# A change to a kernel

A Trainium2 kernel in Tile for eight cores. Each change is traced through the code before it is run; then its result is given, and at the end why.

## The inputs

From the reference program:

~~~python
D_MODEL = 1024
BATCH = 1
SEQ = 512
DEPTH = 1
N_META = 16
RET_HEADS = 4
RET_QK_DIM = D_MODEL // RET_HEADS
RET_WIDTH = 2 * D_MODEL
RET_V_DIM = RET_WIDTH // RET_HEADS
RET_CHUNK = 64
GLA_HEADS = 4
GLA_K_DIM = (D_MODEL // 2) // GLA_HEADS
GLA_WIDTH = D_MODEL
GLA_V_DIM = GLA_WIDTH // GLA_HEADS
GLA_GATE_RANK = 16
GLA_GATE_TAU = 16.0
GLA_CHUNK = 16
ROPE_BASE = 10000.0
EPS = 1e-6
IN_SIZES = (RET_HEADS * RET_QK_DIM, RET_HEADS * RET_QK_DIM, RET_WIDTH, RET_WIDTH,
            GLA_HEADS * GLA_K_DIM, GLA_HEADS * GLA_K_DIM, GLA_WIDTH, GLA_WIDTH,
            GLA_GATE_RANK, D_MODEL, D_MODEL)
IN_COLS = sum(IN_SIZES)
kernel_name = "hybrid_retention_gla_gated_merge"
_drawn_inputs = setup_float32
def setup_float32(seed: int = 0) -> dict:
    key = jax.random.key(0)
    ks = jax.random.split(key, 12)
    f = jnp.float32
    gk_dim = GLA_HEADS * GLA_K_DIM
    return {
        "x": jax.random.normal(ks[0], (BATCH, SEQ, D_MODEL), f),
        "meta_tokens": jax.random.normal(ks[1], (N_META, D_MODEL), f),
        "norm_gain": 1.0 + 0.02 * jax.random.normal(ks[2], (DEPTH, D_MODEL), f),
        "w_in": jax.random.normal(ks[3], (DEPTH, D_MODEL, IN_COLS), f) * D_MODEL ** -0.5,
        "w_gate_up": jax.random.normal(ks[4], (DEPTH, GLA_GATE_RANK, gk_dim), f) * GLA_GATE_RANK ** -0.5,
        "b_gate": 0.01 * jax.random.normal(ks[5], (DEPTH, gk_dim), f),
        "ret_norm_gain": 1.0 + 0.02 * jax.random.normal(ks[6], (DEPTH, RET_WIDTH), f),
        "gla_norm_gain": 1.0 + 0.02 * jax.random.normal(ks[7], (DEPTH, GLA_WIDTH), f),
        "w_branch_ret": jax.random.normal(ks[8], (DEPTH, RET_WIDTH, D_MODEL), f) * RET_WIDTH ** -0.5,
        "w_branch_gla": jax.random.normal(ks[9], (DEPTH, GLA_WIDTH, D_MODEL), f) * GLA_WIDTH ** -0.5,
        "w_out": jax.random.normal(ks[10], (DEPTH, D_MODEL, D_MODEL), f) * D_MODEL ** -0.5,
        "final_norm_gain": 1.0 + 0.02 * jax.random.normal(ks[11], (D_MODEL,), f),
    }
def setup_float32(seed=0):
    import zlib
    import numpy as np
    out = dict(_drawn_inputs(seed))
    spreads = {}
    factors = {'norm_gain': 3.193,
     'b_gate': 29.745,
     'ret_norm_gain': 31.427,
     'gla_norm_gain': 32.69,
     'final_norm_gain': 7.984}
    for name, (base, spread) in spreads.items():
        noise = np.random.default_rng([zlib.crc32(name.encode()), seed]).standard_normal(out[name].shape)
        drawn = base * np.exp(spread * noise) if base else spread * noise
        out[name] = __import__('jax').numpy.asarray(drawn.astype(out[name].dtype))
    for name, factor in factors.items():
        out[name] = (out[name] * factor).astype(out[name].dtype)
    return out
def setup_inputs():
    return {k: jnp.asarray(v).astype(jnp.bfloat16) for k, v in setup_float32(0).items()}
~~~

## The kernel

This version passes the check below. Parts that the changes do not touch are left out, as marked.

~~~python
import numpy as np
from concourse import bass, mybir
from concourse.libnrt import PhysicalAddress, TRN2_NUM_CORES_PER_NODE, get_dma_mask_from_physical, logical_to_physical_core_id
from concourse.kernels.custom_comms.operand import DstId, remote_transfer
BF = mybir.dt.bfloat16
F32 = mybir.dt.float32
ACT = mybir.ActivationFunctionType
ALU = mybir.AluOpType
EPS = 1e-6
GROUPS = [list(range(8))]
XR = 96
RW = 512 - XR
SW = 1024
GW = 256 + XR
def input_shard_spec():
    return {}
def rope_tables():
    half = 128
    inv = 10000.0 ** (-np.arange(half, dtype=np.float64) / half)
    pos = np.arange(528, dtype=np.float64)
    ang = inv[:, None] * pos[None, :]
    cs = np.stack([np.cos(ang), np.sin(ang)], axis=1).astype(np.float32)
    dec = np.zeros((4, 128, 10), np.float32)
    for h in range(4):
        lg = np.log1p(-(2.0 ** (-5.0 - h)))
        for t in range(5):
            p = 16.0 + 128 * t + np.arange(128) if t < 4 else np.arange(128) % 32 * 1.0
            dec[h, :, t] = np.exp((p - 264.0) * lg)
            dec[h, :, 5 + t] = np.exp((264.0 - p) * lg) / 16.0
    return cs, dec
def kernel(tc, ins, outs):
    with tc.manual_schedule():
        body(tc, ins, outs)
def body(tc, ins, outs):
    import ml_dtypes
    nc = tc.nc
    out = outs[0]
    x, w_in = ins["x"], ins["w_in"]
    cs_np, dec_np = rope_tables()
    cs_d = nc.inline_tensor(cs_np.astype(ml_dtypes.bfloat16), name="rope_cs")
    dec_d = nc.inline_tensor(dec_np, name="decay_c")
    tri = (np.arange(128)[:, None] <= np.arange(128)[None, :]).astype(np.uint8)
    tri_d = nc.inline_tensor(np.tile(tri, (1, 4)), name="tri_c")
    quad = (np.arange(128)[:, None] % 32 == np.arange(128)[None, :] % 32).astype(np.float32) / 1024.0
    quad_d = nc.inline_tensor(quad, name="quad_c")
    with tc.sbuf_pool(name="const", bufs=1) as const, tc.sbuf_pool(name="main", bufs=1) as main, \
            tc.sbuf_pool(name="w2", bufs=1) as w2p, tc.sbuf_pool(name="pre", bufs=1) as pre, \
            tc.sbuf_pool(name="s2", bufs=1) as S2, tc.sbuf_pool(name="ph1", bufs=2) as B, tc.psum_pool(name="p2a", bufs=1) as P2A:
        xt = main.tile([128, 5, 1024], BF, name="xt")
        gain8 = const.tile([8, 128], BF, name="gain8")
        quadm = const.tile([128, 128], F32, name="quadm")
        w1 = main.tile([128, 8, 512], BF, name="w1")
        def w_src(col, n, k0=0, k1=8):
            return w_in[0, 128 * k0:128 * k1, bass.ds(col, n)].rearrange("(k p) c -> p k c", p=128)
        warm = const.tile([128, 512], BF, name="warm")
        neghalf = const.tile([128, 5], F32, name="neghalf")
        ident = const.tile([128, 128], BF, name="ident")
        ones = const.tile([128, 1], F32, name="ones")
        ss = main.tile([128, 5], F32, name="ss")
        pa = P2A.tile([128, 512], F32, name="pa")
        def warmup(n, w=512, pa=pa):
            for _ in range(n):
                nc.tensor.matmul(pa[:, 0:w], warm[:, 0:128], warm[:, 0:w], start=True, stop=True)
        fr_w = const.tile([128, 1], F32, name="fr_w")
        nc.vector.memset(warm[:], 0.0)
        nc.vector.memset(neghalf[:], -0.5)
        nc.vector.memset(ones[:], 1.0)
        nc.vector.memset(ss[:], 1.0)
        nc.vector.memset(xt[0:32, 4, :], 0.0)
        nc.gpsimd.memset(ident[:], 1.0)
        nc.gpsimd.affine_select(ident[:], ident[:], pattern=[[1, 128]], compare_op=ALU.is_equal, fill=0.0, base=0, channel_multiplier=-1)
        warmup(17, 256)
        nc.sync.dma_start(out=xt[:, 0, :], in_=x[0, 0:128, :])
        nc.scalar.dma_start(out=xt[:, 1, :], in_=x[0, 128:256, :])
        nc.scalar.dma_start(out=gain8[:], in_=ins["norm_gain"][0, :].rearrange("(k p) -> k p", p=128))
        nc.scalar.activation(fr_w[:], neghalf[:, 0:1], ACT.Square)
        pid = nc.partition_id()
        col1 = nc.s_assert_within(pid * 512 + (pid // 4) * 5136 + 2048, 2048, 2048 + 7 * 512 + 5136)
        nc.sync.dma_start(out=w1[:, 0:4, :], in_=w_src(col1, 512, 0, 4))
        nc.sync.dma_start(out=w1[:, 4:8, :], in_=w_src(col1, 512, 4, 8))
        trim = const.tile([128, 128], BF, name="trim")
        gainT = const.tile([128, 8], F32, name="gainT")
        nc.scalar.dma_start(out=xt[:, 2, :], in_=x[0, 256:384, :])
        nc.scalar.dma_start(out=xt[:, 3, :], in_=x[0, 384:512, :])
        nc.scalar.dma_start(out=xt[0:16, 4, :], in_=ins["meta_tokens"][:, :])
        nc.scalar.dma_start(out=quadm[:], in_=quad_d[:, :])
        hg = pid % 4
        wlr = const.tile([128, 8, 16], BF, name="wlr")
        wup = const.tile([16, 128], BF, name="wup")
        bg16 = const.tile([128, 1], BF, name="bg16")
        nbg = const.tile([128, 1], F32, name="nbg")
        tri_t = const.tile([128, 4, 128], mybir.dt.uint8, name="tri_t")
        dec = const.tile([128, 10], F32, name="dec")
        hg = nc.s_assert_within(hg, 0, 3)
        KS = 5
        uTa = main.tile([128, KS, 512], BF, name="uTa")
        uTb = main.tile([128, 8 - KS, 512], BF, name="uTb")
        uMa = main.tile([128, KS, 32], BF, name="uMa")
        uMb = main.tile([128, 8 - KS, 32], BF, name="uMb")
        def U(k, c0=0, c1=512):
            return uTa[:, k, c0:c1] if k < KS else uTb[:, k - KS, c0:c1]
        def UM(k, n=32):
            return uMa[:, k, 0:n] if k < KS else uMb[:, k - KS, 0:n]
        stage = main.tile([128, 4, SW], BF, name="stage")
        recv = main.tile([64, 8, SW], BF, name="recv")
        allf = [main.tile([128, 8, 256], BF, name=f"allf{i}") for i in range(2)]
        flag = main.tile([128, 16], BF, name="flag")
        flags = main.tile([128, 8, 16], BF, name="flags")
        nc.gpsimd.memset(flag[:], 1.0)
        w2 = main.tile([128, 8, max(RW, GW)], BF, name="w2")
        v5 = main.tile([128, 5, 512], BF, name="v5")
        S5 = main.tile([128, 5, 512], BF, name="S5")
        G4 = xt[:, 0:4, 0:512]
        hgain = main.tile([128, 512], BF, name="hgain")
        wr = w2p.tile([128, 16, 1024], BF, name="wr")
        wg2 = w2p.tile([128, 8, 1024], BF, name="wg2")
        wo = w2p.tile([128, 8, 1024], BF, name="wo")
        xres = [main.tile([128, 256], BF, name=f"xres{i}") for i in range(2)]
        fgain = main.tile([128, 256], BF, name="fgain")
        R = main.tile([128, 5], F32, name="R")
        R2 = main.tile([128, 5], F32, name="R2")
        Rh = main.tile([128, 5], F32, name="Rh")
        Rs = main.tile([128, 4], F32, name="Rs")
        Rd = main.tile([128, 4], F32, name="Rd")
        nRd = main.tile([128, 1], F32, name="nRd")
        Rd2 = main.tile([128, 4], F32, name="Rd2")
        def xpose(P, t):
            n = 128 if t < 4 else 32
            if t < 4:
                pta = P.tile([128, KS, 128], BF, name="ps")
                ptb = P.tile([128, 8 - KS, 128], BF, name="ps") if t < 3 else P2A.tile([128, 8 - KS, 128], BF, name="pt3")
            else:
                pt = P2A.tile([128, 8, 32], BF, name="pt0")
                pta, ptb = pt[:, 0:KS, :], pt[:, KS:8, :]
            for k in range(8):
                nc.tensor.transpose((pta[:, k, 0:n] if k < KS else ptb[:, k - KS, 0:n]), xt[0:n, t, k * 128:k * 128 + 128], ident[0:n, 0:n])
            da, db = (uTa[:, :, 128 * t:128 * t + 128], uTb[:, :, 128 * t:128 * t + 128]) if t < 4 else (uMa[:], uMb[:])
            nc.vector.tensor_tensor(da, pta[:, 0:KS, 0:n], gainT[:, 0:KS].unsqueeze(2).to_broadcast([128, KS, n]), ALU.mult)
            for k in range(KS, 8):
                nc.scalar.mul(db[:, k - KS, :], ptb[:, k - KS, 0:n], gainT[:, k:k + 1])
        def sumsq(t):
            n = 128 if t < 4 else 32
            if t in (0, 2):
                sq = pre.tile([128, 1024], BF, name="sqd")
                nc.vector.tensor_tensor_reduce(sq[:n], xt[:n, t, :], xt[:n, t, :], 1.0 / 1024, 0.0, ALU.mult, ALU.add, ss[:n, t:t + 1])
            else:
                sq = pre.tile([128, 1024], BF, name="sqa")
                nc.scalar.activation(sq[:n], xt[:n, t, :], ACT.Square, scale=1.0 / 32, accum_out=ss[:n, t:t + 1])
        def rstd_a(a, b):
            nc.vector.tensor_scalar(R[:, a:b], ss[:, a:b], EPS, None, ALU.add)
            nc.gpsimd.tensor_tensor(R[:, a:b], R[:, a:b], neghalf[:, a:b], ALU.pow)
        def rstd_b(a, b):
            nc.vector.tensor_tensor(R2[:, a:b], R[:, a:b], R[:, a:b], ALU.mult)
        def load_k(dst, name, a, b):
            nc.sync.dma_start(out=dst[:, a:b, :], in_=ins[name][0, 128 * a:128 * b, :].rearrange("(k p) c -> p k c", p=128))
        def load_phase2():
            nc.sync.dma_start(out=fgain[:], in_=ins["final_norm_gain"][:].rearrange("(g f) -> g f", g=4).unsqueeze(1).to_broadcast([4, 32, 256]))
            for X in range(2):
                src = x[0, 256 * X:256 * X + 256, :].rearrange("(l c) (g f) -> c g l f", c=8, g=4)[bass.ds(pid, 1)]
                nc.sync.dma_start(out=xres[X][:], in_=src.rearrange("o g l f -> (o g) l f"))
            load_k(wg2, "w_branch_gla", 0, 4)
            load_k(wg2, "w_branch_gla", 4, 8)
            for q in range(3):
                load_k(wr, "w_branch_ret", 4 * q, 4 * q + 4)
            load_k(wr, "w_branch_ret", 12, 16)
        def load_wo(q):
            nc.sync.dma_start(out=wo[:, 2 * q:2 * q + 2, :], in_=ins["w_out"][0, 256 * q:256 * q + 256, :].rearrange("(k p) c -> p k c", p=128))
        def proj512(P, ts, w, mid=None):
            pss = [P.tile([128, 512], F32, name="ps") for t in ts]
            for hf in range(2):
                for i, (ps, t) in enumerate(zip(pss, ts)):
                    for k in range(4 * hf, 4 * hf + 4):
                        nc.tensor.matmul(ps[:], U(k, 128 * t, 128 * t + 128), w[:, k, :], start=k == 0, stop=k == 7, skip_group_check=True)
                if hf == 0 and mid is not None:
                    mid()
            return pss
        def proj_first(P, w, early):
            pss = [P.tile([128, 512], F32, name="ps") for t in range(2)]
            def half(t, hf):
                for k in range(4 * hf, 4 * hf + 4):
                    nc.tensor.matmul(pss[t][:], U(k, 128 * t, 128 * t + 128), w[:, k, :], start=k == 0, stop=k == 7, skip_group_check=True)
# ... lines 182 to 198 left out
        def ret_g(P, B, t):
            ps = P.tile([128, 512], F32, name="ps")
            for k in range(8):
                nc.tensor.matmul(ps[:, 0:RW], U(k, 128 * t, 128 * t + 128), w2[:, k, 0:RW], start=k == 0, stop=k == 7)
            sg = B.tile([128, RW], BF, name="sg")
            nc.scalar.activation(sg[:], ps[:, 0:RW], ACT.Silu, scale=R[:, t:t + 1])
            (nc.vector if t < 3 else nc.gpsimd).tensor_tensor(G4[:, t, 0:RW], sg[:], hgain[:, 0:RW], ALU.mult)
        def av_mm(P, t):
            ps = P.tile([128, 512], F32, name="ps") if t < 3 else P2A.tile([128, 512], F32, name="pt3")
            for J in range(t + 1):
                nc.tensor.matmul(ps[:], S5[:, J, 128 * t:128 * t + 128], v5[:, J, :], start=J == 0, stop=False)
            nc.tensor.matmul(ps[:], S5[:, 4, 128 * t:128 * t + 128], v5[:, 4, :], start=False, stop=True)
            return ps
        def av_stat(B, t, ps):
            st = B.tile([128, 6], F32, name="st")
            mv = B.tile([128, 2], F32, name="mv")
            rs = B.tile([128, 1], F32, name="rs")
            nc.vector.bn_stats(st[:], ps[:])
            nc.vector.bn_aggr(mv[:], st[:])
            nc.vector.tensor_scalar(rs[:], mv[:, 1:2], Rd2[:, t:t + 1], EPS, ALU.mult, ALU.add)
            nc.gpsimd.tensor_tensor(rs[:], rs[:], neghalf[:, 0:1], ALU.pow)
            return mv, rs
        def ret_av(P, B, t):
            ps = av_mm(P, t)
            mv, rs = av_stat(B, t, ps)
            av_out(B, t, ps, mv, rs)
        def av_out(B, t, ps, mv, rs):
            on = B.tile([128, 512], BF, name="on")
            nc.vector.scalar_tensor_tensor(on[:], ps[:], mv[:, 0:1], G4[:, t, :], ALU.subtract, ALU.mult)
            nc.vector.tensor_scalar(stage[:, t, 0:512], on[:], rs[:], Rd[:, t:t + 1], ALU.mult, ALU.mult)
        def ret_av01(P, B):
            ps0 = av_mm(P, 0)
            mv0, rs0 = av_stat(B, 0, ps0)
            nc.gpsimd.tensor_tensor(rs0[:], rs0[:], nRd[:], ALU.mult)
            tc0 = B.tile([128, 512], BF, name="on")
            nc.scalar.activation(tc0[:], ps0[:], ACT.Identity, scale=-1.0, bias=mv0[:, 0:1])
            ps1 = av_mm(P, 1)
            mv1, rs1 = av_stat(B, 1, ps1)
            nc.vector.tensor_tensor(tc0[:], tc0[:], G4[:, 0, :], ALU.mult)
            nc.scalar.mul(stage[:, 0, 0:512], tc0[:], rs0[:])
            av_out(B, 1, ps1, mv1, rs1)
        def gla_m(P, B, ts):
            for ps, t in zip(proj512(P, ts, w1), ts):
                gla_me(B, t, ps)
        def gla_me(B, t, ps):
            if True:
                tm = B.tile([128, 512], BF, name="tm")
                nc.scalar.activation(tm[:], ps[:], ACT.Tanh, scale=Rh[:, t:t + 1])
                nc.vector.tensor_scalar(stage[:, t, 512:1024], tm[:], 0.5, 0.5, ALU.mult, ALU.add)
        def gla_gp(P, t):
            ps = P.tile([128, 512], F32, name="ps")
            for k in range(8):
                nc.tensor.matmul(ps[:, 0:GW], U(k, 128 * t, 128 * t + 128), w2[:, k, 0:GW], start=k == 0, stop=k == 7)
            return ps
        def gla_ge(B, t, ps):
            sg = B.tile([128, 256], BF, name="sg")
            nc.scalar.activation(sg[:, 0:256], ps[:, 0:256], ACT.Silu, scale=R[:, t:t + 1])
            nc.vector.tensor_tensor(G4[:, t, 0:256], sg[:, 0:256], hgain[:, 0:256], ALU.mult)
            nc.scalar.activation(stage[:, t, 256:GW], ps[:, 256:GW], ACT.Silu, scale=R[:, t:t + 1])
        gvv = v5[:, :, 0:256]
        Sd = S5[:, 0, :].rearrange("p (a b) -> p a b", a=4)
        S256 = S5[:, 1, 0:256].rearrange("p (a b) -> p a b", a=2)
        S512 = S5[:, 2, :].rearrange("p (a b) -> p a b", a=2)
        Sm = S5[:, 3, :]
        def gla_av(P, B, t):
            terms = [(Sd[:, t, :], gvv[:, t, :])]
            if t % 2 == 1:
                terms.append((S256[:, t // 2, :], gvv[:, t - 1, :]))
            if t >= 2:
                for J in range(2):
                    terms.append((S512[:, J, 128 * (t - 2):128 * (t - 2) + 128], gvv[:, J, :]))
            terms.append((Sm[:, 128 * t:128 * t + 128], gvv[:, 4, :]))
            ps = P.tile([128, 512], F32, name="ps") if t < 3 else P2A.tile([128, 512], F32, name="pt3")
            for i, (a, b) in enumerate(terms):
                nc.tensor.matmul(ps[:, 0:256], a, b, start=i == 0, stop=i == len(terms) - 1)
            junk = B.tile([128, 256], BF, name="junk")
            so = B.tile([128, 1], F32, name="so")
            nc.scalar.activation(junk[:], ps[:, 0:256], ACT.Square, scale=Rs[:, t:t + 1], accum_out=so[:])
            og = B.tile([128, 256], BF, name="og")
            nc.vector.tensor_scalar(so[:], so[:], EPS, None, ALU.add)
            nc.gpsimd.tensor_tensor(so[:], so[:], neghalf[:, 0:1], ALU.pow)
            nc.vector.tensor_tensor(og[:], ps[:, 0:256], G4[:, t, 0:256], ALU.mult)
            nc.vector.tensor_scalar(stage[:, t, 0:256], og[:], so[:], R[:, t:t + 1], ALU.mult, ALU.mult)
        def meta_v(ps, w, n):
            for kk in range(2):
                for j in range(4):
                    nc.tensor.matmul(ps[32 * j:32 * j + 32, 0:n], UM(2 * j + kk), w[:, 2 * j + kk, 0:n],
                                     start=kk == 0, stop=kk == 1, skip_group_check=True)
        with tc.collective(replica_groups=GROUPS, shared_outs=[recv[:], allf[0][:], allf[1][:], flags[:]], sems=4) as cc:
            def a2a(t, c0, c1):
                cc.remote_dma_broadcast_einops(recv[16 * t:16 * t + 16, :, c0:c1], stage[:, t, c0:c1],
                                               remote_sem=cc.sems[t // 2], rearrange="R (r S) f -> S r R f")
            def a2a_early(t, n=512):
                a2a(t, 512, 512 + n)
            def a2a_late(t):
                a2a(t, 0, 512)
            def a2a_wait(X):
                cc.wait_inc(cc.sems[X], 64, acquire=[recv[32 * X:32 * X + 32]])
            def prologue(P, pa):
                pgn = P.tile([128, 8], BF, name="ps")
                nc.tensor.transpose(pgn[:], gain8[:], ident[0:8, 0:8])
                nc.vector.tensor_copy(gainT[:], pgn[:])
                xpose(P, 0)
                warmup(2, pa=pa)
                xpose(P, 1)
                warmup(2, pa=pa)
                sumsq(0)
                sumsq(1)
                nc.gpsimd.memset(trim[:], 1.0)
                nc.gpsimd.affine_select(trim[:], trim[:], pattern=[[1, 128]], compare_op=ALU.is_ge, fill=0.0, base=0, channel_multiplier=-1)
            fins = [S2.tile([128, 256], BF, name=f"fin{X}") for X in range(2)]
            def rxv(X):
                return recv[32 * X:32 * X + 32]
            def gate_mul(X, eng):
                rx = rxv(X)
                eng.tensor_tensor(rx[:, 0:4, RW:512], rx[:, 0:4, RW:512], rx[:, 4:8, 256:GW], ALU.mult)
            def phase2(P2):
                SRC = [(4 + j // 2, j % 2) for j in range(8)] + [(hh, b) for hh in range(4) for b in range(4)]
                WK = [("g", j) for j in range(8)] + [("r", k) for k in range(16)]
                gts = [S2.tile([128, 2, 256], BF, name=f"gt{X}") for X in range(2)]
                oTs = [S2.tile([128, 24, 32], BF, name=f"oT{X}") for X in range(2)]
                ptp = {(0, 8): (P2A, "pt0"), (8, 16): (P2A, "pa"), (16, 24): (P2, "pt2")}
                pbr = [P2.tile([128, 256], F32, name=f"pb{X}") for X in range(2)]
                pbg = {}
                epst = S2.tile([128, 1], F32, name="epst")
                dum2 = S2.tile([128, 1], F32, name="dum2")
                nc.gpsimd.memset(epst[:], EPS)
                def gate(X):
                    pg = P2.tile([128, 2, 256], F32, name="po")
                    idx = ident[32 * X:32 * X + 32, 32 * X:32 * X + 32]
                    for i in range(2):
                        for cg in range(4):
                            nc.tensor.matmul(pg[32 * cg:32 * cg + 32, i, :], idx, rxv(X)[:, 4 + cg // 2 + 2 * i, 512 + 256 * (cg % 2):768 + 256 * (cg % 2)],
                                             start=True, stop=True, skip_group_check=True)
                    nc.scalar.copy(gts[X][:], pg[:])
                def trans(X, a, b, eng):
                    idx = ident[32 * X:32 * X + 32, 32 * X:32 * X + 32]
                    pool, nm = ptp[(a, b)]
                    pt = pool.tile([128, b - a, 32], BF, name=nm)
                    for j in range(a, b):
                        s, blk = SRC[j]
                        nc.tensor.transpose(pt[:, j - a, :], rxv(X)[:, s, 128 * blk:128 * blk + 128], idx)
                    if eng is nc.scalar:
                        eng.copy(oTs[X][:, a:b, :], pt[:])
                    else:
                        eng.tensor_copy(oTs[X][:, a:b, :], pt[:])
                def branch(X, a, b):
                    if a == 0:
                        pbg[X] = P2.tile([128, 256], F32, name="pbg")
                    for j in range(a, b):
                        kind, k = WK[j]
                        w, dst = (wg2, pbg[X]) if kind == "g" else (wr, pbr[X])
                        first, last = j in (0, 8), j in (7, 23)
                        for cg in range(4):
                            nc.tensor.matmul(dst[32 * cg:32 * cg + 32, :], oTs[X][:, j, :], w[:, k, 256 * cg:256 * cg + 256],
                                             start=first, stop=last, skip_group_check=True)
                def merge_g(X):
                    mm = S2.tile([128, 2, 256], BF, name=f"mm{X}")
                    nc.vector.tensor_tensor(mm[:, 1, :], pbg[X][:], gts[X][:, 1, :], ALU.mult)
                    return mm
                def merge_mul(X, mm):
                    for q in range(2):
                        c = slice(128 * q, 128 * q + 128)
                        nc.vector.tensor_tensor(mm[:, 0, c], pbr[X][:, c], gts[X][:, 0, c], ALU.mult)
                def merge_t(X, mm):
                    mT = S2.tile([128, 2, 128], BF, name=f"mT{X}")
                    pt = [P2A.tile([128, 128], F32, name="pt3"), P2A.tile([128, 128], F32, name="pt0")]
                    for q in range(2):
                        for i in (1, 0):
                            nc.tensor.matmul(pt[q][:], mm[:, i, 128 * q:128 * q + 128], ident[:], start=i == 1, stop=i == 0, skip_group_check=True)
                    nc.scalar.copy(mT[:, 0, :], pt[0][:])
                    nc.vector.tensor_copy(mT[:, 1, :], pt[1][:])
                    return mT
                def resid(X):
                    po = P2.tile([128, 256], F32, name="po" if X == 0 else "pbg")
                    nc.tensor.matmul(po[:], ident[:], xres[X][:], start=True, stop=False, skip_group_check=True)
                    return po
                def merge_b(mT, po, ks):
                    for k in ks:
                        for cg in range(4):
                            nc.tensor.matmul(po[32 * cg:32 * cg + 32, :], mT[:, k % 2, 32 * (k // 2):32 * (k // 2) + 32], wo[:, k, 256 * cg:256 * cg + 256],
                                             start=False, stop=k == 7, skip_group_check=True)
                def merge_sq(X, po):
                    hh = S2.tile([128, 256], BF, name="hh")
                    fs = S2.tile([128, 1], F32, name=f"fs{X}")
                    nc.scalar.activation(hh[:], po[:], ACT.Square, accum_out=fs[:])
                    hg_ = S2.tile([128, 256], F32, name=f"hg{X}")
                    nc.vector.tensor_tensor(hg_[:], po[:], fgain[:], ALU.mult)
                    return fs, hg_
                def rnorm(X, fs):
                    pf = P2.tile([128, 1], F32, name="pt2")
                    nc.tensor.matmul(pf[:], quadm[:], fs[:], start=True, stop=True)
                    fr = S2.tile([128, 1], F32, name=f"fr{X}")
                    nc.scalar.activation(fr[:], pf[:], ACT.Sqrt, bias=epst[:])
                    return fr
                def final(X, hg_, fr):
                    nc.vector.reciprocal(fr[:], fr[:])
                    fin = fins[X]
                    nc.vector.tensor_scalar(fin[:], hg_[:], fr[:], None, ALU.mult)
# ... lines 398 to 428 left out
                merge_b(mT1, po1, (1, 3, 5, 7))
                fs1, hg1 = merge_sq(1, po1)
                fr1 = rnorm(1, fs1)
                final(1, hg1, fr1)
            def send():
                node = TRN2_NUM_CORES_PER_NODE
                for arm in tc.SwitchCoreId([mybir.EngineType.Pool], n=2 * node):
                    base = arm.logical - arm.logical % 8
                    ph = [logical_to_physical_core_id((base + r) % node, arm.node_id_4, trn_type="TRN2") for r in range(8)]
                    rank = arm.logical % 8
                    assert ph[rank] == arm.pa.phys
                    masks = [get_dma_mask_from_physical(p, ph[0]) for p in ph]
                    dst = PhysicalAddress.from_phys(ph[0])
                    inc = sum(bin(m).count("1") for m in masks)
                    def put(sem, src, to):
                        cc.remote_dma_fused([remote_transfer(
                            dst_ids=[DstId(rid=dst.rid, pnc=dst.pnc)], dma_engine_mask=masks[rank],
                            remote_sem=cc.sems[sem].sem, src=src, dst=to)])
                    put(2, flag[:], flags[:, rank, :])
                    for X in range(2):
                        put(2 + X, fins[X][:], allf[X][:, rank, :])
                    if rank == 0:
                        cc.wait_inc(cc.sems[2], 2 * inc, acquire=[allf[0][:], flags[:]])
                        cc.wait_inc(cc.sems[3], inc, acquire=[allf[1][:]])
            def store(X):
                with tc.If(pid == 0):
                    for g2 in range(2):
                        eng = nc.sync if g2 == 0 else nc.scalar
                        eng.dma_start(out=out[0, 256 * X:256 * X + 256, 512 * g2:512 * g2 + 512].rearrange("(l c) (g f) -> g l c f", c=8, g=2),
                                      in_=allf[X][64 * g2:64 * g2 + 64, :, :])
            with tc.If(pid < 4) as cmp:
                with tc.psum_pool(name="rP", bufs=5) as P:
                    h = nc.s_assert_within(pid, 0, 3)
                    with tc.sbuf_pool(name="ra", bufs=1) as A:
                        wk = A.tile([128, 8, 256], BF, name="wk")
                        nc.sync.dma_start(out=wk[:], in_=w_src(1024 + h * 256, 256))
                        wq = A.tile([128, 8, 256], BF, name="wq")
                        nc.sync.dma_start(out=wq[:], in_=w_src(h * 256, 256))
                        nc.sync.dma_start(out=dec[:], in_=dec_d[bass.ds(hg, 1), :, :].rearrange("o p a -> (o p) a"))
                        tk = A.tile([128, 2, 528], BF, name="tk")
                        nc.sync.dma_start(out=tk[:], in_=cs_d[:, :, :])
                        nc.sync.dma_start(out=w2[:, :, 0:256], in_=w_src(4096 + h * 512, 256))
                        nc.sync.dma_start(out=w2[:, :, 256:RW], in_=w_src(4096 + h * 512 + 256, RW - 256))
                        nc.sync.dma_start(out=hgain[:], in_=ins["ret_norm_gain"][0:1, bass.ds(h * 512, 512)].to_broadcast([128, 512]))
                        load_phase2()
                        pw = P2A.tile([128, 512], F32, name="pa")
                        prologue(P, pw)
                        kTm = A.tile([128, 2, 4, 32], BF, name="kTm")
                        nc.gpsimd.memset(kTm[:], 0.0)
                        vs = A.tile([128, 5], F32, name="vs")
                        pv = proj_first(P, w1, False)
                        rstd_b(0, 2)
                        nc.vector.tensor_tensor(vs[:, 0:2], R2[:, 0:2], dec[:, 5:7], ALU.mult)
                        nc.vector.tensor_scalar(v5[:, 0, :], pv[0][:], vs[:, 0:1], None, ALU.mult)
                        nc.scalar.mul(v5[:, 1, :], pv[1][:], vs[:, 1:2])
                        rstd_a(2, 5)
                        rstd_b(2, 5)
                        nc.vector.tensor_tensor(vs[:, 2:4], R2[:, 2:4], dec[:, 7:9], ALU.mult)
                        pv = proj512(P, (2, 3), w1)
                        nc.vector.tensor_scalar(v5[:, 2, :], pv[0][:], vs[:, 2:3], None, ALU.mult)
                        nc.scalar.mul(v5[:, 3, :], pv[1][:], vs[:, 3:4])
                        psm = P2A.tile([128, 512], F32, name="pt3")
                        meta_v(psm, w1, 512)
                        nc.vector.tensor_tensor(Rd[:], R[:, 0:4], dec[:, 0:4], ALU.mult)
                        nc.vector.tensor_tensor(Rd2[:], Rd[:], Rd[:], ALU.mult)
                        nc.vector.tensor_scalar(nRd[:], Rd[:, 0:1], -1.0, None, ALU.mult)
                        for t in range(4):
                            nc.gpsimd.tensor_copy(G4[:, t, RW:512], hgain[:, RW:512])
                        nc.gpsimd.memset(stage[:, :, 512:544], 0.0)
                        for t in range(4):
                            a2a_early(t, 32)
                        kT = A.tile([128, 2, 528], BF, name="kT")
                        qT = A.tile([128, 2, 512], BF, name="qT")
                        for (w, dst, tab, meta) in ((wk, kT, tk, True), (wq, qT, tk[:, :, 16:528], False)):
                            n = 528 if meta else 512
                            raw = A.tile([128, 2, 528], BF, name="raw%d" % meta)
                            for half in range(2):
                                if meta and half == 1:
                                    pm = P2A.tile([128, 32], F32, name="pa")
                                    nc.tensor.matmul(pm[:, 0:1], quadm[0:32, :], R2[0:32, 4:5], start=True, stop=True)
                                    nc.vector.tensor_scalar(vs[:, 4:5], pm[:, 0:1], 1024.0, dec[:, 9:10], ALU.mult, ALU.mult)
                                    nc.vector.tensor_scalar(v5[:, 4, :], psm[:], vs[:, 4:5], None, ALU.mult)
                                ps = P.tile([128, 512], F32, name="ps")
                                for k in range(8):
                                    nc.tensor.matmul(ps[:], w[:, k, half * 128:half * 128 + 128], U(k), start=k == 0, stop=k == 7)
                                nc.scalar.copy(raw[:, half, n - 512:n], ps[:])
                                if meta:
                                    pm = P2A.tile([128, 32], F32, name="pt0")
# ... lines 517 to 519 left out
                            mc = A.tile([128, 2, 528], BF, name="mc%d" % meta)
                            ms = A.tile([128, 2, 528], BF, name="ms%d" % meta)
# ... lines 522 to 529 left out
                        def scores(J):
                            n = 512 - 128 * J
                            ps = P.tile([128, 512], F32, name="ps")
                            for half in range(2):
                                nc.tensor.matmul(ps[:, 0:n], kT[:, half, 16 + 128 * J:144 + 128 * J], qT[:, half, 128 * J:512], start=half == 0, stop=half == 1)
                            nc.vector.tensor_tensor(S5[:, J, 128 * J:128 * J + 128], ps[:, 0:128], trim[:], ALU.mult)
                            if J < 3:
                                nc.scalar.copy(S5[:, J, 128 * J + 128:512], ps[:, 128:n])
                        ps = P.tile([128, 512], F32, name="ps")
                        for half in range(2):
                            nc.tensor.matmul(ps[:], kTm[:, half].rearrange("p a b -> p (a b)"), qT[:, half, :], start=half == 0, stop=half == 1)
                        nc.scalar.copy(S5[:, 4, :], ps[:])
                        scores(0)
                        scores(1)
                        scores(2)
                        ret_av01(P, B)
                        scores(3)
                        a2a_late(0)
                        a2a_late(1)
                        nc.gpsimd.memset(wo[0:1, 0, 0:1], 0.0)
                        load_wo(0)
                        ret_g(P, B, 2)
                        ret_av(P, B, 2)
                        a2a_late(2)
                        nc.gpsimd.memset(wo[0:1, 2, 0:1], 0.0)
                        load_wo(1)
                        ret_g(P, B, 3)
                with tc.psum_pool(name="rP2", bufs=1) as P2:
                    a2a_wait(0)
                    gate_mul(0, nc.vector)
                    ret_av(None, B, 3)
                    a2a_late(3)
                    nc.gpsimd.memset(wo[0:1, 4, 0:1], 0.0)
                    load_wo(2)
                    load_wo(3)
                    phase2(P2)
            with cmp.Else():
                with tc.psum_pool(name="gP", bufs=5) as P:
                    g = nc.s_assert_within(pid, 4, 7) - 4
                    with tc.sbuf_pool(name="ga", bufs=1) as A, tc.sbuf_pool(name="gb", bufs=2) as C:
                        nc.gpsimd.dma_start(out=tri_t[:], in_=tri_d[:, :].rearrange("p (a b) -> p a b", a=4))
                        nc.sync.dma_start(out=wlr[:], in_=w_in[0, :, 9216:9232].rearrange("(k p) c -> p k c", p=128))
                        wgk = A.tile([128, 8, 128], BF, name="wgk")
                        nc.sync.dma_start(out=wgk[:], in_=w_src(6656 + g * 128, 128))
                        nc.sync.dma_start(out=bg16[:], in_=ins["b_gate"][0:1, bass.ds(hg * 128, 128)].rearrange("o p -> p o"))
                        nc.sync.dma_start(out=wup[:], in_=ins["w_gate_up"][0, :, bass.ds(hg * 128, 128)])
                        wgq = A.tile([128, 8, 128], BF, name="wgq")
                        nc.sync.dma_start(out=wgq[:], in_=w_src(6144 + g * 128, 128))
                        wgv = A.tile([128, 8, 256], BF, name="wgv")
                        nc.sync.dma_start(out=wgv[:], in_=w_src(7168 + g * 256, 256))
                        nc.sync.dma_start(out=w2[:, :, 0:256], in_=w_src(8192 + g * 256, 256))
                        nc.sync.dma_start(out=w2[:, :, 256:GW], in_=w_src(4096 + RW + g * 512, XR))
                        nc.sync.dma_start(out=hgain[:, 0:256], in_=ins["gla_norm_gain"][0:1, bass.ds(g * 256, 256)].to_broadcast([128, 256]))
                        load_phase2()
                        pw = P2A.tile([128, 512], F32, name="pa")
                        prologue(P, pw)
                        kmr = A.tile([128, 4, 32], BF, name="kmr")
                        nc.gpsimd.memset(kmr[:], 0.0)
                        nc.gpsimd.memset(Sd, 0.0)
                        psS = pw[:].rearrange("p (a b) -> p a b", a=4)
                        pv = proj_first(P, w1, True)
                        nc.vector.tensor_scalar(Rh[:, 0:2], R[:, 0:2], 0.5, None, ALU.mult)
                        rstd_b(0, 5)
                        tms = []
                        for t in range(2):
                            tm = B.tile([128, 512], BF, name="tm")
                            nc.scalar.activation(tm[:], pv[t][:], ACT.Tanh, scale=Rh[:, t:t + 1])
                            tms.append(tm)
                        nc.vector.tensor_scalar(nbg[:], bg16[:], -1.0, None, ALU.mult)
                        nc.vector.tensor_scalar(Rh[:, 2:4], R[:, 2:4], 0.5, None, ALU.mult)
                        nc.vector.tensor_scalar(Rs[:], R[:, 0:4], 1.0 / 16, None, ALU.mult)
                        dumm = A.tile([128, 1], F32, name="dumm")
                        nc.scalar.activation(dumm[:], neghalf[:, 0:1], ACT.Softplus)
                        pl = P.tile([128, 5, 16], F32, name="ps")
                        for t in range(5):
                            for k in range(8):
                                lhs = U(k, 128 * t, 128 * t + 128) if t < 4 else UM(k)
                                n = 128 if t < 4 else 32
                                nc.tensor.matmul(pl[0:n, t, :], lhs, wlr[:, k, :], start=k == 0, stop=k == 7, skip_group_check=True)
                        gln = A.tile([128, 5, 16], BF, name="gln")
                        nc.vector.tensor_tensor(gln[:, 0:4, :], pl[:, 0:4, :], R[:, 0:4].unsqueeze(2).to_broadcast([128, 4, 16]), ALU.mult)
                        nc.vector.tensor_scalar(gln[0:32, 4, :], pl[0:32, 4, :], R[0:32, 4:5], None, ALU.mult)
                        gq = A.tile([128, 512], BF, name="gq")
                        gk = A.tile([128, 528], BF, name="gk")
                        pk = P.tile([128, 512], F32, name="ps")
                        for k in range(8):
                            nc.tensor.matmul(pk[:], wgk[:, k, :], U(k), start=k == 0, stop=k == 7)
                        pgl = P.tile([16, 544], BF, name="ps")
                        for t in range(4):
                            nc.tensor.transpose(pgl[:, 16 + 128 * t:144 + 128 * t], gln[:, t, :], ident[:])
                        nc.tensor.transpose(pgl[:, 0:16], gln[0:16, 4, :], ident[0:16, 0:16])
                        glrT = A.tile([16, 528], BF, name="glrT")
                        nc.vector.tensor_copy(glrT[:], pgl[:, 0:528])
                        pm = P2A.tile([128, 32], F32, name="pt0")
                        for k in range(8):
                            nc.tensor.matmul(pm[:, 0:16], wgk[:, k, :], UM(k, 16), start=k == 0, stop=k == 7)
                        nc.tensor.matmul(pm[:, 16:17], quadm[0:32, :], R2[0:32, 4:5], start=True, stop=True)
                        pq = P2A.tile([128, 512], F32, name="pt3")
                        for k in range(4):
                            nc.tensor.matmul(pq[:], wgq[:, k, :], U(k), start=k == 0, stop=False, skip_group_check=True)
                        R2m = A.tile([128, 1], F32, name="R2m")
# ... lines 631 to 638 left out
                        sp = A.tile([128, 528], F32, name="sp")
                        psz = P.tile([128, 512], F32, name="ps")
                        nc.tensor.matmul(psz[:], wup[:], glrT[:, 16:528], start=True, stop=True)
                        pm = P2A.tile([128, 32], F32, name="pt0")
# ... lines 643 to 649 left out
                        cum = A.tile([128, 528], F32, name="cum")
                        nc.vector.tensor_tensor_scan(cum[:], ones[:].to_broadcast([128, 528]), sp[:], 0.0, ALU.mult, ALU.add)
                        pc = A.tile([128, 2, 4], F32, name="pc")
                        cx = cum[:, 16:528]
                        gkx = gk[:, 16:528]
                        ql = {L: A.tile([128, 512], BF, name=f"ql{L}") for L in (32, 64, 128, 256, 512)}
                        kl = {L: A.tile([128, 512], BF, name=f"kl{L}") for L in (32, 64, 128, 256, 512)}
                        qm = A.tile([128, 512], BF, name="qm")
                        km = A.tile([128, 16], BF, name="km")
                        def level_sub(L, full):
                            nb_ = 512 // L
                            d = C.tile([128, 512], F32, name="d")
# ... lines 662 to 665 left out
                            e = C.tile([128, 512], BF, name="e")
                            f = C.tile([128, 512], BF, name="f")
# ... lines 668 to 673 left out
                            def mults():
                                nc.vector.tensor_tensor(v3(ql[L][:])[:, :, qs], v3(e[:])[:, :, qs], v3(gq[:])[:, :, qs], ALU.mult)
                                nc.vector.tensor_tensor(v3(kl[L][:])[:, :, ks], v3(f[:])[:, :, ks], v3(gkx)[:, :, ks], ALU.mult)
                            return mults
                        def level_big():
# ... lines 679 to 682 left out
                            e5 = A.tile([128, 512], BF, name="e5")
                            e2 = A.tile([128, 512], BF, name="e2")
                            em = A.tile([128, 528], BF, name="em")
# ... lines 686 to 693 left out
                            def mults():
                                v2 = lambda a: a.rearrange("p (n r) -> p n r", r=256)
                                nc.vector.tensor_tensor(v2(ql[256][:])[:, :, 128:256], v2(e2[:])[:, :, 128:256], v2(gq[:])[:, :, 128:256], ALU.mult)
                                nc.vector.tensor_tensor(v2(kl[256][:])[:, :, 0:128], v2(e2[:])[:, :, 0:128], v2(gkx)[:, :, 0:128], ALU.mult)
                                nc.vector.tensor_tensor(qm[:], em[:, 16:528], gq[:], ALU.mult)
                                nc.vector.tensor_tensor(km[:], em[:, 0:16], gk[:, 0:16], ALU.mult)
                                nc.vector.tensor_copy(kmr[:, :, 0:16], km[:].unsqueeze(1).to_broadcast([128, 4, 16]))
                                nc.vector.tensor_tensor(ql[512][:, 256:512], e5[:, 256:512], gq[:, 256:512], ALU.mult)
                                nc.vector.tensor_tensor(kl[512][:, 0:256], e5[:, 0:256], gkx[:, 0:256], ALU.mult)
                            return mults
                        def gvproj(t, ev):
                            ps = P.tile([128, 512], F32, name="ps")
                            if t < 4:
                                for k in range(8):
                                    nc.tensor.matmul(ps[:, 0:256], U(k, 128 * t, 128 * t + 128), wgv[:, k, :], start=k == 0, stop=k == 7)
                            else:
                                meta_v(ps, wgv, 256)
                            sc = R2[:, t:t + 1] if t < 4 else R2m[:]
                            if ev == 0:
                                nc.vector.tensor_scalar(gvv[:, t, :], ps[:, 0:256], sc, None, ALU.mult)
                            else:
                                nc.scalar.mul(gvv[:, t, :], ps[:, 0:256], sc)
                        gvproj(0, 1)
                        m32 = level_sub(32, True)
                        gvproj(1, 0)
                        m64 = level_sub(64, False)
                        gvproj(2, 0)
                        m32()
                        gvproj(3, 0)
                        m128 = level_sub(128, False)
                        gvproj(4, 0)
                        m64()
                        for t in range(4):
                            for b in range(4):
                                c = 128 * t + 32 * b
                                nc.tensor.matmul(psS[32 * b:32 * b + 32, t, 32 * b:32 * b + 32], kl[32][:, c:c + 32], ql[32][:, c:c + 32], start=True, stop=True, skip_group_check=True)
                        mbig = level_big()
                        m128()
                        pg = [gla_gp(P, 0), gla_gp(P, 1)]
                        for L in (64, 128):
                            hf = L // 2
                            for t in range(4):
                                for b in range(128 // L):
                                    c = 128 * t + L * b
                                    nc.tensor.matmul(psS[L * b:L * b + hf, t, L * b + hf:L * b + L], kl[L][:, c:c + hf], ql[L][:, c + hf:c + L], start=True, stop=True, skip_group_check=True)
                        mbig()
                        nc.vector.copy_predicated(Sd, tri_t[:], psS)
                        nc.scalar.activation(dumm[:], neghalf[:, 0:1], ACT.Silu)
                        gla_ge(B, 0, pg[0])
                        gla_ge(B, 1, pg[1])
                        pm2 = proj512(P, (2,), w1)
                        gla_me(B, 2, pm2[0])
                        ps = P2A.tile([128, 512], F32, name="pt3")
                        nc.tensor.matmul(ps[:], kmr[:].rearrange("p a b -> p (a b)"), qm[:], start=True, stop=True)
                        nc.vector.tensor_copy(Sm, ps[:])
                        ps = P.tile([128, 512], F32, name="ps")
                        for m in range(2):
                            nc.tensor.matmul(ps[:, 256 * m:256 * m + 256], kl[512][:, 128 * m:128 * m + 128], ql[512][:, 256:512], start=True, stop=True, skip_group_check=True)
                        nc.scalar.copy(S5[:, 2, :], ps[:])
                        ps = P2A.tile([128, 256], F32, name="pt0")
                        for m in range(2):
                            nc.tensor.matmul(ps[:, 128 * m:128 * m + 128], kl[256][:, 256 * m:256 * m + 128], ql[256][:, 256 * m + 128:256 * m + 256], start=True, stop=True, skip_group_check=True)
                        nc.vector.tensor_copy(S5[:, 1, 0:256], ps[:, 0:256])
                        pm3 = proj512(P, (3,), w1)
                        gla_av(P, B, 0)
                        gla_av(P, B, 1)
                        a2a_late(0)
                        a2a_late(1)
                        nc.gpsimd.memset(wo[0:1, 0, 0:1], 0.0)
                        load_wo(0)
                        gla_me(B, 3, pm3[0])
                        a2a_early(2)
                        a2a_early(3)
                        gla_ge(B, 2, gla_gp(P, 2))
                        gla_av(P, B, 2)
                        a2a_late(2)
                        nc.gpsimd.memset(wo[0:1, 2, 0:1], 0.0)
                        load_wo(1)
                        gla_ge(B, 3, gla_gp(P, 3))
                with tc.psum_pool(name="gP2", bufs=1) as P2:
                    a2a_wait(0)
                    gate_mul(0, nc.vector)
                    gla_av(None, B, 3)
                    a2a_late(3)
                    nc.gpsimd.memset(wo[0:1, 4, 0:1], 0.0)
                    load_wo(2)
                    load_wo(3)
                    phase2(P2)
            send()
            store(0)
            store(1)
~~~

## The check

Each version is built for the chip and then run in the instruction-level simulator with its race detector on. The run must end, and the outputs must be finite and agree with the reference within bounds. A version can fail by a data race, a semaphore race, a deadlock, NaN or inf, wrong values, a read of memory that it has not written, or a refusal by the build. The simulator fills memory that was never written with NaN and refuses most reads of bytes that still belong to an earlier tile. Tile gives a tile its slot at its first write; tiles of one tag take their slots in the order in which the code first writes them, while other ready work may be reordered; a deadlock over slots is found when the kernel is built.

## Change 1, to the kernel above

~~~diff
--- before.py
+++ after.py
@@ -8,7 +8,7 @@
 ALU = mybir.AluOpType
 EPS = 1e-6
 GROUPS = [list(range(8))]
-XR = 96
+XR = 144
 RW = 512 - XR
 SW = 1024
 GW = 256 + XR
@@ -83,7 +83,6 @@
         nc.scalar.dma_start(out=xt[:, 2, :], in_=x[0, 256:384, :])
         nc.scalar.dma_start(out=xt[:, 3, :], in_=x[0, 384:512, :])
         nc.scalar.dma_start(out=xt[0:16, 4, :], in_=ins["meta_tokens"][:, :])
-        nc.scalar.dma_start(out=quadm[:], in_=quad_d[:, :])
         hg = pid % 4
         wlr = const.tile([128, 8, 16], BF, name="wlr")
         wup = const.tile([16, 128], BF, name="wup")
@@ -294,14 +293,14 @@
                 a2a(t, 0, 512)
             def a2a_wait(X):
                 cc.wait_inc(cc.sems[X], 64, acquire=[recv[32 * X:32 * X + 32]])
-            def prologue(P, pa):
+            def prologue(P, pa, n1, n2):
                 pgn = P.tile([128, 8], BF, name="ps")
                 nc.tensor.transpose(pgn[:], gain8[:], ident[0:8, 0:8])
                 nc.vector.tensor_copy(gainT[:], pgn[:])
                 xpose(P, 0)
-                warmup(2, pa=pa)
+                warmup(n1, pa=pa)
                 xpose(P, 1)
-                warmup(2, pa=pa)
+                warmup(n2, pa=pa)
                 sumsq(0)
                 sumsq(1)
                 nc.gpsimd.memset(trim[:], 1.0)
@@ -465,6 +464,7 @@
                         wq = A.tile([128, 8, 256], BF, name="wq")
                         nc.sync.dma_start(out=wq[:], in_=w_src(h * 256, 256))
                         nc.sync.dma_start(out=dec[:], in_=dec_d[bass.ds(hg, 1), :, :].rearrange("o p a -> (o p) a"))
+                        nc.sync.dma_start(out=quadm[:], in_=quad_d[:, :])
                         tk = A.tile([128, 2, 528], BF, name="tk")
                         nc.sync.dma_start(out=tk[:], in_=cs_d[:, :, :])
                         nc.sync.dma_start(out=w2[:, :, 0:256], in_=w_src(4096 + h * 512, 256))
@@ -472,7 +472,7 @@
                         nc.sync.dma_start(out=hgain[:], in_=ins["ret_norm_gain"][0:1, bass.ds(h * 512, 512)].to_broadcast([128, 512]))
                         load_phase2()
                         pw = P2A.tile([128, 512], F32, name="pa")
-                        prologue(P, pw)
+                        prologue(P, pw, 2, 2)
                         kTm = A.tile([128, 2, 4, 32], BF, name="kTm")
                         nc.gpsimd.memset(kTm[:], 0.0)
                         vs = A.tile([128, 5], F32, name="vs")
@@ -575,6 +575,7 @@
                         nc.sync.dma_start(out=wup[:], in_=ins["w_gate_up"][0, :, bass.ds(hg * 128, 128)])
                         wgq = A.tile([128, 8, 128], BF, name="wgq")
                         nc.sync.dma_start(out=wgq[:], in_=w_src(6144 + g * 128, 128))
+                        nc.sync.dma_start(out=quadm[:], in_=quad_d[:, :])
                         wgv = A.tile([128, 8, 256], BF, name="wgv")
                         nc.sync.dma_start(out=wgv[:], in_=w_src(7168 + g * 256, 256))
                         nc.sync.dma_start(out=w2[:, :, 0:256], in_=w_src(8192 + g * 256, 256))
@@ -582,7 +583,7 @@
                         nc.sync.dma_start(out=hgain[:, 0:256], in_=ins["gla_norm_gain"][0:1, bass.ds(g * 256, 256)].to_broadcast([128, 256]))
                         load_phase2()
                         pw = P2A.tile([128, 512], F32, name="pa")
-                        prologue(P, pw)
+                        prologue(P, pw, 0, 1)
                         kmr = A.tile([128, 4, 32], BF, name="kmr")
                         nc.gpsimd.memset(kmr[:], 0.0)
                         nc.gpsimd.memset(Sd, 0.0)
@@ -742,7 +743,6 @@
                         gla_ge(B, 0, pg[0])
                         gla_ge(B, 1, pg[1])
                         pm2 = proj512(P, (2,), w1)
-                        gla_me(B, 2, pm2[0])
                         ps = P2A.tile([128, 512], F32, name="pt3")
                         nc.tensor.matmul(ps[:], kmr[:].rearrange("p a b -> p (a b)"), qm[:], start=True, stop=True)
                         nc.vector.tensor_copy(Sm, ps[:])
@@ -754,6 +754,7 @@
                         for m in range(2):
                             nc.tensor.matmul(ps[:, 128 * m:128 * m + 128], kl[256][:, 256 * m:256 * m + 128], ql[256][:, 256 * m + 128:256 * m + 256], start=True, stop=True, skip_group_check=True)
                         nc.vector.tensor_copy(S5[:, 1, 0:256], ps[:, 0:256])
+                        gla_me(B, 2, pm2[0])
                         pm3 = proj512(P, (3,), w1)
                         gla_av(P, B, 0)
                         gla_av(P, B, 1)
~~~

### Trace

1. The diff, in order.
- `XR = 96` becomes 144: RW 416 to 368, GW 352 to 400. This touches the widths of `w2`, the `sg` tag, the `G4` slices, stage columns 256:GW and `gate_mul`.
- The load of `quadm` leaves the scalar queue ahead of the branch.
- `prologue` gains `n1, n2`, the counts of its two warm-ups on the `pa` tile passed in.
- Retention arm: `quadm` is loaded on sync after `dec`; the call is `prologue(P, pw, 2, 2)`.
- GLA arm: `quadm` is loaded on sync after `wgq`; the call is `prologue(P, pw, 0, 1)`.
- GLA arm: `gla_me(B, 2, pm2[0])` moves from before the `Sm` product to after the S256 copy. Tags: `ps` (5 slots) and `tm` (2 slots).

2. XR, weight columns. Retention loads `w2[:, :, 0:256]` from 4096 + h*512, then `w2[:, :, 256:RW]` with `RW - 256` = 112 columns, from 4352 + h*512. Together they cover the head's gate columns 0..367. GLA loads `w2[:, :, 256:GW]`, 144 wide, from `w_src(4096 + RW + g * 512, XR)`. For g = 0 that is 4464..4607; for g = 1, 4976..5119; for g = 3, 6000..6143. The head's gate region is 512 wide and ends at 4096 + 2048 = 6144. So 368 + 144 = 512, with no gap or overlap, and destination width 400 - 256 equals 144.

3. Space. `w2` has max(RW, GW) columns: 416 before, max(368, 400) = 400 now, so 8 * 400 * 2 = 6400 bytes per partition against 6656. The `sg` tile in `ret_g` shrinks from 416 to 368 columns. Nothing printed grows, so no total is needed.

4. Matmul widths. `gla_gp` writes `ps[:, 0:GW]` = 400 fp32 = 1600 bytes, within the 2 KiB bank to which the Trainium skill limits a matmul output. `ret_g` writes 368 columns, 1472 bytes. Both read `w2[:, k, 0:400]` or `w2[:, k, 0:368]`, exactly the ranges loaded in step 2. Closed.

5. Are all columns of `G4` on a retention core written under the new split? `ret_g` writes `G4[:, t, 0:RW]` = 0:368, and `nc.gpsimd.tensor_copy(G4[:, t, RW:512], hgain[:, RW:512])` writes 368:512 for t = 0..3. `av_out` reads all 512. The calls of `ret_g` for t = 0 and 1 are not printed; for t = 2 and 3 they precede `ret_av`. Both writers follow RW, and both operands of the copy are SBUF, legal for GpSimd. No hole opens.

6. Does the exchange carry the extra columns? GLA writes `stage[:, t, 256:GW]` = 256:400 from `ps[:, 256:GW]`; `gla_av` writes 0:256; `gla_me` writes 512:1024. `a2a_late` sends 0:512, so 256:400 travels in the late part, after `gla_ge` for each t: t = 0 and 1 before `gla_av(0)`, t = 2 before `a2a_late(2)`, t = 3 before `a2a_late(3)`. The receiver forms `rx[:, 0:4, RW:512]` times `rx[:, 4:8, 256:GW]`: 144 columns on each side. Sources 0..3 are the heads, 4..7 the matching g, so column 368 + i of head h meets gate column 368 + i of that head. Values are right.

7. What of stage columns 400:512 on GLA cores, sent but written by no printed line? Before, the set was 352:512; now it is a strict subset. One question is who reads the received copies. `trans` takes sources 4..7 only at blocks 0 and 1, columns 0:256; `gate` reads 512:1024; `gate_mul` reads up to 400. None reads 400:512 of a GLA source, and the change creates no new unwritten byte. The second `gate_mul` call is in the left-out part of `phase2`; its ranges come from the same function.

8. Semaphore counts. `a2a` increments `cc.sems[t // 2]` once per transfer, whatever its width. The transfer ranges are fixed constants (0:512, 512:1024, and 512:544 from retention). None depends on XR, so the wait of 64 meets the same increments.

9. `quadm`: who writes it before each read? Retention reads it in `nc.tensor.matmul(pm[:, 0:1], quadm[0:32, :], ...)`, long after the sync load in that arm. GLA reads it at `pm[:, 16:17]`, after its own sync load. `rnorm` inside `phase2` reads it in both arms. Nothing outside the arms reads it: `send` and `store` use `flag`, `flags`, `fins` and `allf`. Each core runs one arm and gets one load under the same name. The source is the full 128 by 128 F32 table and no cast occurs, so the HWDGE rule on casts is kept. The matmul waits on the DMA through Tile's dependence on the tile.

10. Does a first write inside an arm suit a tile declared outside? `quadm` has its own name in the bufs=1 pool `const`, so no other tile rotates through its slot. No tile waits for its release before the kernel ends. A slot wait therefore cannot arise from the later first write.

11. Does GLA's `warmup(0)` leave part of `pw` unwritten? `range(0)` issues nothing after `xpose(P, 0)`, then `warmup(1, pa=pw)` writes `pa[:, 0:512]` with `warm` of zeros: 128 partitions by 512 columns, `start=True`. `psS` is `pw` viewed as 4 by 128. The level products write only blocks of it, and `copy_predicated(Sd, tri_t[:], psS)` reads the whole. With n2 = 1, every word has been written by that one full-width matmul. Had both counts been 0 the upper regions would be unwritten; with 1 they hold zeros. Each level product also uses `start=True` on disjoint blocks, with nothing accumulated. Closed by `w=512`.

12. Slot of `pw`: the earlier `pa` tile was used by the 17 warm-ups on the tensor engine, ahead of the branch. Its release needs nothing after `pw`. Part of `proj_first` is left out and is not guessed at; its printed call does not change.

13. Moved `gla_me(2)`: can a slot cycle form? `ps` tiles in written order: gp0, gp1, pm2, S512, pm3, av0, av1, gp2. Between the old and new places only S512 takes a `ps` slot. Live then: pm2 and S512, with gp0 and gp1 released by `gla_ge`, whose activations precede. Five slots suffice. pm3 is written after the moved reader in code order. If slots rotate, pm2's slot returns at gp2, later still.

14. Engine order after the move. Scalar: `gla_ge(1)`, copy of S512, Tanh of pm2. Vector: Sm copy, S256 copy, then the `stage` write. Tensor: pm2, Sm product, S512 products, S256 products, pm3. The scalar copy waits for the S512 products, which need `kl[512]` and `ql[512]` from `mbig()`, emitted earlier on vector; none waits on the Tanh. The `pt3` and `pt0` products reuse banks whose readers come earlier in the code, not from the moved call. No cycle appears.

15. `tm` order remains tms[0], tms[1], tm2, tm3; nothing between the two places allocates `tm`. Readers of `tms` lie in left-out lines before this point. `stage[:, 2, 512:1024]` is written before `a2a_early(2)`, which still follows `gla_me(B, 3, pm3[0])`. The send sees the finished row.

16. Weighing. No fault was found. The riskiest new access is the whole-tile read of `psS` after only one warm-up; it is closed by `warmup(n2, pa=pa)` with n2 = 1 and full width 512. Next is `quadm`, closed by a load in each arm. The left-out lines remain a small doubt over the split at RW. The forecast is that the version passes.

Verdict before the run: it passes the check (chance of passing: 90 in 100).

### Result

The version passed the check.

## Why change 1 passed

A near version read memory that it had not written, or went out of bounds:

~~~text
concourse.bass_interp.WorkerFailure: Worker process crashed during simulation: 5 (exit code 1), 6 (exit code 1), 7 (exit code 1), 8 (exit code 1)
Worker 5 raised RuntimeError: Attempt to read data for psum tensor pa_1068 (id: 58) accessed memory that's potentially conflicting with
- pa_126 (line 60, id: 1)
(The other workers' errors are in this exception's `raised`, and on stderr.)
~~~

From that version to this one:

~~~diff
--- before.py
+++ after.py
@@ -294,12 +294,12 @@
             def a2a_wait(X):
                 cc.wait_inc(cc.sems[X], 64, acquire=[recv[32 * X:32 * X + 32]])
-            def prologue(P, pa, nw):
+            def prologue(P, pa, n1, n2):
                 pgn = P.tile([128, 8], BF, name="ps")
                 nc.tensor.transpose(pgn[:], gain8[:], ident[0:8, 0:8])
                 nc.vector.tensor_copy(gainT[:], pgn[:])
                 xpose(P, 0)
-                warmup(nw, pa=pa)
+                warmup(n1, pa=pa)
                 xpose(P, 1)
-                warmup(nw, pa=pa)
+                warmup(n2, pa=pa)
                 sumsq(0)
                 sumsq(1)
@@ -473,5 +473,5 @@
                         load_phase2()
                         pw = P2A.tile([128, 512], F32, name="pa")
-                        prologue(P, pw, 2)
+                        prologue(P, pw, 2, 2)
                         kTm = A.tile([128, 2, 4, 32], BF, name="kTm")
                         nc.gpsimd.memset(kTm[:], 0.0)
@@ -584,5 +584,5 @@
                         load_phase2()
                         pw = P2A.tile([128, 512], F32, name="pa")
-                        prologue(P, pw, 0)
+                        prologue(P, pw, 0, 1)
                         kmr = A.tile([128, 4, 32], BF, name="kmr")
                         nc.gpsimd.memset(kmr[:], 0.0)
~~~

The place most likely to break is the read of a whole PSUM tile in the GLA arm: `nc.vector.copy_predicated(Sd, tri_t[:], psS)`, where `psS` views all of `pw`. The level products write only the diagonal and upper 32 by 32 blocks: per `t`, 4 for L = 32, 2 for L = 64 and 4 for L = 128, so 10 of 16. The 6 blocks below the diagonal get no product. The mask leaves them out of the result, but the instruction still reads them.

What fills them is `prologue(P, pw, 0, 1)`: its one `warmup(n2, pa=pa)` writes all 512 columns on 128 partitions, because `w=512` is the default.

The near version passed `prologue(P, pw, 0)`, so neither warm-up ran on `pw`. Its message reports a read of `pa_1068` conflicting with `pa_126`; line 60 is where the first `pa` tile, that of the 17 warm-ups, is made. The repair adds a write to GLA's `pw` alone, so `pa_1068` is `pw`, in the four workers that run the GLA arm. The deciding rule, that the simulator refuses most reads of bytes still belonging to an earlier tile, comes from the check's statement and shows in the message.

The other risk, the split at `XR`, holds because 368 + 144 = 512 in the loads, in `G4` and in `gate_mul`. `quadm` is loaded in each arm before that arm's reads.

On a chip. No chip run of this version is shown, and a pass in the simulator leaves that open.

The trace in hindsight. The forecast was right. Step 11 decided it: the read of `psS` and the one full-width warm-up.

Step 11 is false in "the upper regions would be unwritten": the 6 blocks below the diagonal would be; the upper ones are written by L = 64 and L = 128.

Step 8 is false in "increments `cc.sems[t // 2]` once per transfer": each sender adds 2 to every receiver, 16 over eight cores. Early and late sends for two `t` make 4 * 16 = 64, so its conclusion stands.

Step 15 rested on left-out lines for the readers of `tms`, step 7 for the second `gate_mul` call, and step 12 for `proj_first`. The pass settles, for the simulator, the moved `gla_me` and the later `quadm` load.

To carry over. When a change drops warm-up matmuls that write a PSUM tile, check whether a later masked whole-tile read relies on them for blocks that no other product writes; a mask does not remove the read.
